# Two-layer four-branch model step with differential attention and paged decode

A Trainium2 kernel in Tile, and a series of changes to it. Each change is traced through the code, then its result is given.

For each layer, `drive` runs one projection after another on TensorE from weights that the `Ring` splits into high and low parts, and each PSUM result goes to an eviction function such as `ev_rope` or `ev_gate_d`. Attention, paged decode, pooling and layer normalisation are generators in `side`; `step_side` advances the front one between matmuls and `drain_side` empties the queue. SBUF and PSUM tiles come from tagged pools whose default is one slot per tag, so heads and phases reuse the slots of `e0` to `e7`, `od`, `ms`, `gd`, `s0` and `s1`. Data dependencies and slot releases are tracked automatically. SP, which issues the input and page loads, keeps its written order, while ready work on other engines may be reordered.

## The inputs

The reference program's inputs, by name, type and shape:

~~~text
x_prompt: float32 [1, 1024, 1024]
x_sample: float32 [8, 4, 1024]
cache_k: float32 [2, 80, 128, 4, 2, 64]
cache_v: float32 [2, 80, 128, 4, 128]
page_table: int32 [8, 8]
state_pool: float32 [2, 8, 15, 512]
state_sconv: float32 [2, 8, 2, 512]
state_cconv: float32 [2, 8, 30, 512]
c_prompt: float32 [1, 1024]
c_sample: float32 [8, 1024]
w_ada: float32 [2, 1024, 3072]
b_ada: float32 [2, 3072]
g_pre: float32 [2, 1024]
g_post: float32 [2, 1024]
w_in: float32 [2, 1024, 10752]
w_pool: float32 [2, 4, 128, 128]
pool_scale: float32 [2, 512]
w_sconv: float32 [2, 3, 512]
w_cconv: float32 [2, 31, 512]
b_cconv: float32 [2, 512]
g_cnorm: float32 [2, 512]
b_cnorm: float32 [2, 512]
lambda_qk: float32 [2, 4, 64]
g_subln: float32 [2, 128]
w_branch: float32 [2, 4, 512, 1024]
w_o: float32 [2, 1024, 1024]
~~~

## The kernel

This version passes the check below. Parts that the changes do not touch are left out, as marked.

~~~python
import math
from collections import deque
from contextlib import ExitStack
import concourse.bass as bass
import concourse.tile as tile
from concourse import mybir
from concourse._compat import with_exitstack
F32 = mybir.dt.float32
F32R = mybir.dt.float32r
BF16 = mybir.dt.bfloat16
I32 = mybir.dt.int32
AF = mybir.ActivationFunctionType
ALU = mybir.AluOpType
AX = mybir.AxisListType
P = 128
D = 1024
SEQ = 1024
DEPTH = 2
NB = 8
NT = 4
NS = NB * NT
T = SEQ + NS
TB = T // 3
NPR = SEQ - 2 * TB
KC = D // P
HD = 64
NH = 4
PAST = 1024
PAGE = 128
NPG = PAST // PAGE
NPOOL = NB * NPG + NB * NPG // 4
POOL_BUF = 15
EPS = 1e-6
NEG = -1e30
NV = 8
O_A, O_B, O_C, O_HB = 0, 512, 1024, 1536
O_VAL, O_GL = 2048, 2560
O_Q, O_K, O_V = 3072, 3584, 4096
O_MG, O_MRG = 4608, 6656
BR_A, BR_B, BR_C, BR_D = 0, 1, 2, 3
MERGE_ORDER = (BR_A, BR_B, BR_D, BR_C)
# ... lines 42 to 58 left out
UNITS = layer_units()
NU = len(UNITS)
NWO = 8
assert len(set(UNITS)) == NU == 108
VEC = {}
# ... lines 64 to 68 left out
NVEC = _o
CST = {}
# ... lines 71 to 74 left out
NCST = _o
@with_exitstack
def step_kernel(ctx, tc, xT, wst, wada, kc, vc, ptab, stp, sts, stc, cT, vecs, wpool, lamqk, cst, rope,
# ... lines 78 to 80 left out
    class Pool:
        def __init__(self, name, side=None, bufs=1, **kw):
            self.g = tc.tile_pool(name=name, bufs=bufs, side=side, **kw)
            self.p = self.g.__enter__()
        def __call__(self, tag, *dims, rows=P, bufs=None, dt=F32):
            return self.p.tile([rows, *dims], dt, tag=tag, name=f"{tag}_t", bufs=bufs)
        def close(self):
            self.g.__exit__(None, None, None)
    LEFT, RIGHT = "left", "right"
    def R(ap):
        return ap.bitcast(F32R)
# ... lines 92 to 104 left out
    GG = const("GG", KC, 9)
# ... lines 106 to 109 left out
    pt = const.p.tile([1, NB * NPG], I32, tag="pt", name="pt_t")
# ... lines 111 to 119 left out
    def mm():
        i = psm["i"]
        psm["i"] += 1
        if psm["M"] is not None and i % 5 >= 2:
            return psm["M"]("m2", 512, bufs=3)[:, 0:TB]
        return psA("mm", 512)[:, 0:TB]
    def ms(n=512):
        return psA("ms", 512)[:, 0:n]
    def cv(name, l, i=0, n=1):
        o, _ = VEC[name]
        return vec[:, l, o + i:o + i + n]
    def cc(name, rows=P):
        o, w = CST[name]
        return cs[:rows, o:o + w]
    ident = cc("ident")
    class Ring:
        def __init__(self, pool, nst, nhl):
            self.pool, self.nst, self.nhl = pool, nst, nhl
            self.q, self.fin, self.st, self.hl = [], [], {}, {}
            self.nd = self.ns = 0
        def add(self, src):
            self.q.append(src)
            self.fin.append(False)
            return len(self.q) - 1
        def pump(self, upto, eng=None):
            while True:
# ... lines 146 to 155 left out
                sc.activation(out=R(hi), in_=st, func=AF.Copy)
                (eng or ve).tensor_tensor(out=R(lo), in0=st, in1=hi, op=ALU.subtract)
                self.hl[i] = (hi, lo)
                self.ns += 1
        def get(self, i, k=KC):
            assert i in self.hl, (i, self.ns, self.nd)
            return self.hl[i]
        def done(self, i, eng=None, ahead=2):
            self.fin[i] = True
            del self.hl[i]
            self.pump(i + ahead, eng)
    NST, NHL = 2, 3
    rmain = Ring(wp, NST, NHL)
    def gemm(out, pairs, first=True, last=True, hook=None):
        n = len(pairs)
        for i, (lh, rh) in enumerate(pairs):
            te.matmul(out=out, lhsT=R(lh), rhs=R(rh), start=first and i == 0, stop=last and i == n - 1)
            if hook and i % 8 == 7 and i < n - 1:
                hook()
    def three(wh, wl, xh, xl, nk, c0, n):
        pr = []
        for k in range(nk):
            pr.append((wh[:, k], xh[:, k, c0:c0 + n]))
            pr.append((wh[:, k], xl[:, k, c0:c0 + n]))
            pr.append((wl[:, k], xh[:, k, c0:c0 + n]))
        return pr
    side, fill, later, nxt = deque(), deque(), deque(), deque()
    def step_side(n=1):
        for _ in range(n):
            while side:
                try:
                    next(side[0])
                    break
                except StopIteration:
                    side.popleft()
    def skip(n):
        for _ in range(n):
            yield
    def drain_side():
        while side:
            step_side()
    def step_fill(n):
        for _ in range(n):
            if fill:
                fill.popleft()[1]()
    def drain_fill(tag=None):
        while fill and (tag is None or any(t == tag for t, _ in fill)):
            fill.popleft()[1]()
    def after_item():
        while later:
            later.popleft()()
        while nxt:
            later.append(nxt.popleft())
    def flush():
        after_item()
        after_item()
# ... lines 212 to 234 left out
    def make_A(l):
        g = cv("g_pre", l, 0, 8).unsqueeze(2).to_broadcast([P, 8, 9])
        ve.scalar_tensor_tensor(out=Am, in0=modT[l][:, 8:16], scalar=1.0, in1=g, op0=ALU.add, op1=ALU.mult)
    def make_G(l):
        g = cv("g_post", l, 0, 8).unsqueeze(2).to_broadcast([P, 8, 9])
        ve.tensor_tensor(out=GG, in0=modT[l][:, 16:24], in1=g, op=ALU.mult)
    def samp(m):
        return m[:, :, 1:9].unsqueeze(2).to_broadcast([P, KC, NT, NB])
    def scols(ap):
        return ap.rearrange("p k (t b) -> p k t b", b=NB)
    def npr(b):
        return TB if b < 2 else NPR
    def rstd_of(ssq, out, scale, n=TB):
        pb = ms(n)
        te.matmul(out=pb, lhsT=ones, rhs=ssq, start=True, stop=True)
        sc.activation(out=out, in_=pb, func=AF.Sqrt, bias=epsc, scale=scale)
        ve.reciprocal(out=out, in_=out)
    def norm_stats(x, t, rs):
# ... lines 253 to 259 left out
        rstd_of(rs[:, 0], rs[:, 0], 1.0 / D)
    def norm_apply(l, b, x, t, rs, hh, hl):
        cl = slice(b * TB, (b + 1) * TB)
        n = npr(b)
# ... lines 264 to 298 left out
    def layer(l, pos, h, near, far):
        hh, hl, hpool = h
        vdone = [False] * NH
        def weights(i, n=P):
            return [w.rearrange("p (k n) -> p k n", n=n) for w in rmain.get(i)]
        def drive(units, sides=1, fills=(0,), order=None):
            items = order or [(u, b) for u in range(len(units)) for b in range(3)]
            left = {u: 3 for u in range(len(units))}
            for n, (u, b) in enumerate(items):
                key, ev = units[u]
                i = pos[key]
                wh, wl = weights(i)
                pb = mm()
                gemm(pb, three(wh, wl, hh, hl, KC, b * TB, TB), hook=step_side if sides else None)
                left[u] -= 1
                ev(b, pb)
                after_item()
                if left[u] == 0:
                    rmain.done(i)
                elif order:
                    rmain.pump(i + 2)
                if sides:
                    step_side()
                step_fill(fills[n % len(fills)])
        ep = Pool(f"ep{l}", near, reuse_waits="tile")
        psS = psm["S"] = Pool(f"psS{l}", space=bass.MemoryType.PSUM)
        knew, qsv = ep("knew", NH, NS), ep("qsv", NH, NS)
        vnew, gds = ep("vnew", NH, P, rows=NS), ep("gds", NH, NS)
        wn, fin, sqd, qf, rsd = ep("wn", P), ep("fin", 64), ep("sqd", 64), ep("qf", 64), ep("rsd", 64)
        sqs = ep("sqs", 256)
        qp_ = Pool(f"qp{l}", near, reuse_waits="tile")
        cosT, sinT = qp_("cos", T), qp_("sin", T)
        qh, ql, kh, kl = (qp_(n, SEQ) for n in ("qh", "ql", "kh", "kl"))
        vh, vl = qp_("vh", 8, P), qp_("vl", 8, P)
        gdt = {}
        sp.dma_start(out=cosT, in_=rope[0])
        sp.dma_start(out=sinT, in_=rope[1])
        def ev_rope(h, is_k):
            dh, dl = (kh, kl) if is_k else (qh, ql)
            st = {}
            def ev(b, pb):
                if b == 0:
                    t = qp_("rop", 4 * TB) if is_k or h else qp_("tbb", T)
                    st["t"] = t.rearrange("p (a b) -> p a b", b=TB)
                sw, rr = st["t"][:, 2 + b % (2 if is_k or h else 1)], st["t"][:, b % 2]
                c = slice(b * TB, (b + 1) * TB)
                for g in range(4):
                    sc.activation(out=sw[32 * (g ^ 1):32 * (g ^ 1) + 32], in_=pb[32 * g:32 * g + 32], func=AF.Copy)
                ve.tensor_tensor(out=rr, in0=pb, in1=cosT[:, c], op=ALU.mult)
                gp.tensor_tensor(out=sw, in0=sw, in1=sinT[:, c], op=ALU.mult)
                ve.tensor_tensor(out=rr, in0=rr, in1=sw, op=ALU.add)
                n = npr(b)
                cp = slice(b * TB, b * TB + n)
                sc.activation(out=R(dh[:, cp]), in_=rr[:, :n], func=AF.Copy)
                ve.tensor_tensor(out=R(dl[:, cp]), in0=rr[:, :n], in1=dh[:, cp], op=ALU.subtract)
                if is_k:
                    gp.dma_start(out=k_o[l, h, :, c], in_=rr)
                if b == 2:
                    sc.activation(out=(knew if is_k else qsv)[:, h], in_=rr[:, n:], func=AF.Copy)
            return ev
        def ev_v(h):
# ... lines 360 to 375 left out
            def ev(b, pb):
                if b == 0:
                    st["t"] = ep("ms", T)
                vcm = st["t"]
                c = slice(b * TB, (b + 1) * TB)
                sc.activation(out=vcm[:, c], in_=pb, func=AF.Copy)
                gp.dma_start(out=v_o[l, h, :, c], in_=vcm[:, c])
                nxt.append(tr((0, 2, 5)[b], (2, 5, 8)[b]))
            return ev
        def ev_gate_d(h):
            def ev(b, pb):
                if b == 0:
                    gdt[h] = qp_("gd", T)
                gd = gdt[h]
                th = qp_("bth", TB, bufs=2)
                sc.activation(out=th, in_=pb, func=AF.Tanh, scale=0.5)
                ve.scalar_tensor_tensor(out=gd[:, b * TB:(b + 1) * TB], in0=th, scalar=1.0, in1=pb, op0=ALU.add, op1=ALU.mult)
                if b == 2:
                    sc.activation(out=gds[:, h], in_=gd[:, SEQ:], func=AF.Copy)
            return ev
        def attn(h):
            E = [[ep(f"e{2 * i + j}", 1024) for j in range(2)] for i in range(2)]
            wt = [ep(f"e{4 + i}", 4, 256) for i in range(4)]
            od, msq = ep("od", 1056), ep("ms", T)
            def wtp(lo, k):
                return wt[2 * lo + k // 4][:, k % 4]
            def a_part(qb):
                n = (qb + 1) * P
                q0 = qb * P
                s = sml[:, qb % 4]
                S = [psS(f"s{j}", 1024) for j in range(2)]
                for j in range(2):
                    r = slice(64 * j, 64 * j + 64)
                    q1 = slice(q0, q0 + P)
                    for c0 in range(0, n, 512):
                        w = min(512, n - c0)
                        wp_ = max(w, 256)
                        out = S[j][:, c0:c0 + wp_]
                        ks = slice(c0, c0 + wp_)
                        gemm(out, [(qh[r, q1], kh[r, ks]), (qh[r, q1], kl[r, ks])], last=False)
                        if c0 + w == n:
                            te.matmul(out=S[j][:, q1], lhsT=identb, rhs=maskb, start=False, stop=False)
                        gemm(out, [(ql[r, q1], kh[r, ks])], first=False)
                    if j == 0:
                        yield
                for j in range(2):
                    ve.tensor_reduce(out=s[:, j:j + 1], in_=S[j][:, :n], axis=AX.X, op=ALU.max)
                    ve.tensor_scalar(out=s[:, 2 + j:3 + j], in0=s[:, j:j + 1], scalar1=-0.125, scalar2=None, op0=ALU.mult)
                for j in range(2):
                    sc.activation(out=E[qb % 2][j][:, :n], in_=S[j][:, :n], func=AF.Exp, bias=s[:, 2 + j:3 + j], scale=0.125,
                                  accum_out=s[:, 4 + j:5 + j])
                ve.reciprocal(out=s[:, 6:8], in_=s[:, 4:6])
                ve.tensor_scalar(out=s[:, 7:8], in0=s[:, 7:8], scalar1=nlam[l], scalar2=None, op0=ALU.mult)
                e0, e1 = E[qb % 2][0][:, :n], E[qb % 2][1][:, :n]
                ve.tensor_scalar(out=e0, in0=e0, scalar1=s[:, 6:7], scalar2=None, op0=ALU.mult)
                ve.scalar_tensor_tensor(out=e0, in0=e1, scalar=s[:, 7:8], in1=e0, op0=ALU.mult, op1=ALU.add)
            def t_part(qb):
                e0 = E[qb % 2][0]
                if qb % 2 == 0:
                    for lo in range(2):
                        gp.memset(wtp(lo, qb + 1)[:, 0:P], 0.0)
                c = slice((qb % 2) * P, (qb % 2) * P + P)
                for k0 in range(0, qb + 1, 4):
                    n = min(4, qb + 1 - k0)
                    pb = ms().rearrange("p (a b) -> p a b", b=P)
                    for k in range(n):
                        te.transpose(out=pb[:, k], in_=e0[:, (k0 + k) * P:(k0 + k + 1) * P], identity=ident)
                    hi, lo = wt[k0 // 4][:, :n, c], wt[2 + k0 // 4][:, :n, c]
                    sc.activation(out=R(hi), in_=pb[:, :n], func=AF.Copy)
                    ve.tensor_tensor(out=R(lo), in0=pb[:, :n], in1=hi, op=ALU.subtract)
            def pv(s):
                pb = ms(256)
                pr = []
                for k in range(2 * s + 2):
                    pr += [(vh[:, k], wtp(0, k)), (vh[:, k], wtp(1, k)), (vl[:, k], wtp(0, k))]
                gemm(pb, pr)
                sc.activation(out=od[:, s * 256:s * 256 + 256], in_=pb, func=AF.Copy)
                sc.activation(out=sqs, in_=pb, func=AF.Square)
            def stat(s):
                pb = ms(256)
                te.matmul(out=pb, lhsT=ones, rhs=sqs, start=True, stop=True)
                ve.tensor_copy(out=msq[:, s * 256:s * 256 + 256], in_=pb)
            for qb in range(10):
                if qb >= 4 and qb % 2 == 0:
                    pv(qb // 2 - 2)
                if qb >= 5 and qb % 2 == 1:
                    stat(qb // 2 - 2)
                if qb >= 2:
                    t_part(qb - 2)
                    yield
                if qb < 8:
                    yield from a_part(qb)
                    yield
            yield
            pv(3)
            yield
            yield
            stat(3)
            m, o = msq[:, :SEQ], od[:, :SEQ]
            sc.activation(out=m, in_=m, func=AF.Sqrt, bias=epsc, scale=1.0 / P)
            for i in range(4):
                c = slice(i * 256, i * 256 + 256)
                ve.reciprocal(out=m[:, c], in_=m[:, c])
                ve.tensor_tensor(out=o[:, c], in0=o[:, c], in1=m[:, c], op=ALU.mult)
                ve.scalar_tensor_tensor(out=o[:, c], in0=o[:, c], scalar=hv[:, l, 12:13], in1=gdt[h][:, c], op0=ALU.mult, op1=ALU.mult)
            gp.dma_start(out=ysp[2 * l + 1, h, :, 0:SEQ], in_=o)
        def decode(p):
            kst, khi, klo = ([ep(f"e{2 * j + i}", 1024) for i in range(2)] for j in range(3))
            kst.append(ep("od", 1056)[:, 0:1024])
            if p == 0:
                kst.append(qp_("gd", T)[:, 0:1024])
            qp = [ep(f"e{6 + i}", NB, P) for i in range(2)]
            S = [psS(f"s{x}", 1024) for x in range(2)]
            def load(i, pages, cache):
                for j, (b, pg) in enumerate(pages):
                    r = sp.value_load(pt[0:1, b * NPG + pg:b * NPG + pg + 1], min_val=0, max_val=NPOOL - 1)
                    sp.dma_start(out=kst[i % len(kst)][:, j * 256:(j + 1) * 256],
                                 in_=cache[l][bass.ds(r, 1), p].rearrange("a p n -> p (a n)"))
            def split(i):
                st, hi, lo = kst[i % len(kst)], khi[i % 2], klo[i % 2]
                sc.activation(out=R(hi), in_=st, func=AF.Copy)
                ve.tensor_tensor(out=R(lo), in0=st, in1=hi, op=ALU.subtract)
                return hi, lo
            def strided(t, rows, o, dims):
                f = t[rows]
                return bass.AP(tensor=f.tensor, offset=f.offset + o, ap=[f.ap[0], *dims])
            ktile = [[(b, 4 * hf + j) for j in range(4)] for b in range(NB) for hf in range(2)]
            vtile = [[(4 * bh + j, pg) for j in range(4)] for pg in range(NPG) for bh in range(2)]
            ns = len(kst)
            for i in range(ns):
                load(i, ktile[i], kc)
            for i in range(2):
                gp.memset(qp[i], 0.0)
                for j in range(2):
                    r = slice(64 * j, 64 * j + 64)
                    src = qsv[r, 2 * p + i].rearrange("p (t b) -> p b t", b=NB)
                    dst = [strided(qp[i], r, x * 64 + j * 32, [[132, 8], [1, 4]]) for x in range(2)]
                    sc.activation(out=R(dst[0]), in_=src, func=AF.Copy)
                    ve.tensor_tensor(out=R(dst[1]), in0=src, in1=dst[0], op=ALU.subtract)
            yield
            cur = {}
            def ahead(i, tiles, cache):
                if i < 16:
                    cur[i] = split(i)
                    if i + ns < 16:
                        load(i + ns, tiles[i + ns], cache)
            ahead(0, ktile, kc)
            yield
            ahead(1, ktile, kc)
            yield
            yield
            for i in range(16):
                b, hf = divmod(i, 2)
                parts = [t.rearrange("p (g x n) -> p g x n", g=4, x=2) for t in cur[i]]
                for x in range(2):
                    for n, w in enumerate(parts):
                        te.matmul(out=S[x][:, hf * 512:hf * 512 + 512], lhsT=R(qp[x][:, b]), rhs=R(w[:, :, x]),
                                  start=b == 0 and n == 0, stop=b == NB - 1 and n == 1)
                ahead(i + 2, ktile, kc)
                yield
            for x in range(2):
                sc.activation(out=R(khi[x][64:128]), in_=S[x][64:128, :], func=AF.Copy)
                sc.activation(out=kst[x][0:64], in_=S[x][0:64, :], func=AF.Copy)
            yield
            while not all(vdone[:2 * p + 3]):
                yield
            pt_ = ep("od", 1056)
            del kst[2]
            dsm = ep("ms", T)
            wd = dsm[:, 0:512].rearrange("p (x g n) -> p x g n", x=2, g=8)
            tmpd = dsm[:, 512:768].rearrange("p (g n) -> p g n", g=8)
            osb = dsm[:, 768:1024]
            pr = [pt_[64 * x:64 * x + 64] for x in range(2)]
            for x in range(2):
                for hf in range(2):
                    c = slice(hf * 512, hf * 512 + 512)
                    pb = ms()
                    te.matmul(out=pb, lhsT=R(shr[64:128]), rhs=R(khi[x][64:128, c]), start=True, stop=True)
                    ve.tensor_tensor(out=pr[x][:, c], in0=kst[x][0:64, c], in1=pb[:64], op=ALU.add)
            yield
            ns = len(kst) + 1
            kst.append(None)
            for i in range(ns - 1):
                load(i, vtile[i], vc)
            Sn_ = ms(64)
            for x in range(2):
                h = 2 * p + x
                gp.memset(qf, 0.0)
                for j in range(2):
# ... lines 565 to 567 left out
                Sn = Sn_[:64, 32 * x:32 * x + 32]
                te.matmul(out=Sn, lhsT=qf, rhs=knew[:, h], start=x == 0, stop=False, skip_group_check=True)
                te.matmul(out=Sn, lhsT=identb[:64, :64], rhs=maskdb, start=False, stop=x == 1, skip_group_check=True)
            for x in range(2):
                r = slice(64 * x, 64 * x + 64)
# ... lines 573 to 578 left out
                ve.reciprocal(out=s[:, 4:5], in_=s[:, 2:3])
                ve.tensor_tensor(out=s[:, 4:5], in0=s[:, 4:5], in1=lamrow[l][r], op=ALU.mult)
                ve.tensor_scalar(out=pe, in0=pe, scalar1=s[:, 4:5], scalar2=None, op0=ALU.mult)
            gp.memset(qp[0], 0.0)
            gp.memset(qp[1], 0.0)
            gp.memset(wn, 0.0)
            ahead(0, vtile, vc)
            yield
            ahead(1, vtile, vc)
            yield
            yield
            for x in range(2):
                pb = ms().rearrange("p (a b) -> p a b", b=64)
                idx = ident[64 * x:64 * x + 64, 64 * x:64 * x + 64]
                for i in range(8):
# ... lines 594 to 599 left out
                ve.tensor_tensor(out=wn[:NS, 32 * x:32 * x + 32], in0=pn[:, 0:32], in1=tmpd[:NS, 0], op=ALU.add)
            def pads(pg):
                w = qp[pg % 2]
                dst = [strided(w, slice(0, P), n * 64, [[32, 2], [132, 8], [1, 4]]) for n in range(2)]
                src = wd[:, :, pg].rearrange("p x (b q) -> p x b q", q=NT)
                sc.activation(out=R(dst[0]), in_=src, func=AF.Copy)
                ve.tensor_tensor(out=R(dst[1]), in0=src, in1=dst[0], op=ALU.subtract)
                return w
            kst[-1] = ep("od", 1056)[:, 0:1024]
            load(ns - 1, vtile[ns - 1], vc)
            nw = [pads(0), pads(1)]
            yield
            yield
            O = psS("s0", 1024)[:, 0:256]
            te.matmul(out=O, lhsT=wn[:NS], rhs=vnew[:, 2 * p:2 * p + 2].rearrange("p a b -> p (a b)"), start=True, stop=False)
            for i in range(16):
                pg, bh = divmod(i, 2)
                parts = cur[i]
                w = nw[pg % 2]
                for j in range(4):
                    b = 4 * bh + j
                    for n, v in enumerate(parts):
                        te.matmul(out=O, lhsT=R(w[:, b]), rhs=R(v[:, j * 256:(j + 1) * 256]), start=False,
                                  stop=i == 15 and j == 3 and n == 1)
                ahead(i + 2, vtile, vc)
                if bh and pg + 2 < NPG:
                    nw[pg % 2] = pads(pg + 2)
                yield
            sc.activation(out=osb, in_=O, func=AF.Copy)
            yield
            pb = ms(64)
            for x in range(2):
                te.matmul(out=pb[:, 32 * x:32 * x + 32], lhsT=osb[:, x * P:(x + 1) * P], rhs=cc("sel")[:, 32 * x:32 * x + 32],
                          start=x == 0, stop=x == 1, skip_group_check=True)
            sc.activation(out=fin, in_=pb, func=AF.Copy)
            sc.activation(out=sqd, in_=pb, func=AF.Square)
            yield
            rstd_of(sqd, rsd, 1.0 / P, 64)
            ve.tensor_tensor(out=fin, in0=fin, in1=rsd, op=ALU.mult)
            ve.scalar_tensor_tensor(out=fin, in0=fin, scalar=hv[:, l, 12:13],
                                    in1=gds[:, 2 * p:2 * p + 2].rearrange("p a b -> p (a b)"), op0=ALU.mult, op1=ALU.mult)
            for x in range(2):
                gp.dma_start(out=ysp[2 * l + 1, 2 * p + x, :, SEQ:], in_=fin[:, 32 * x:32 * x + 32])
        bt = {}
        def ub_cols(b):
            return [(slice(2 + b * TB, 2 + b * TB + npr(b)), slice(0, npr(b)))] + \
                ([(slice(1042, 1074), slice(NPR, TB))] if b == 2 else [])
        def ev_bc(c):
            def ev(b, pb):
                if b == 0:
                    bt["u"] = qp_("rop", 4 * TB)[:, :1074]
                    gp.memset(bt["u"][:, 0:2], 0.0)
                    sp.dma_start(out=bt["u"][:, 1026:1042], in_=sts[l, :, c])
                for d_, s_ in ub_cols(b):
                    sc.activation(out=bt["u"][:, d_], in_=pb[:, s_], func=AF.Copy)
            return ev
        def ev_bh(c):
            def ev(b, pb):
                u = bt["u"]
                if b == 0:
                    bt["t"] = qp_("tbb", T)
                t = bt["t"]
                for d_, s_ in ub_cols(b):
                    ve.tensor_tensor(out=u[:, d_], in0=u[:, d_], in1=pb[:, s_], op=ALU.mult)
                if b == 2:
                    gp.dma_start(out=sp_o[l, :, c], in_=u[:, 1024:1026])
                    gp.dma_start(out=ss_o[l, :, c], in_=u[:, 1058:1074])
                w = [cv("w_sconv", l, 4 * k + c) for k in range(3)]
                jobs = [(t[:, b * TB:b * TB + npr(b)], b * TB, 1)]
                if b == 2:
                    jobs.append((t[:, SEQ:], 1026, 8))
                for dst, o_, s_ in jobs:
                    n = dst.shape[1]
                    ve.tensor_scalar(out=dst, in0=u[:, o_:o_ + n], scalar1=w[0], scalar2=None, op0=ALU.mult)
                    for k in (1, 2):
                        ve.scalar_tensor_tensor(out=dst, in0=u[:, o_ + k * s_:o_ + k * s_ + n], scalar=w[k], in1=dst,
                                                op0=ALU.mult, op1=ALU.add)
            return ev
        def ev_bb(c):
            def ev(b, pb):
                t = bt["t"][:, b * TB:(b + 1) * TB]
                ve.tensor_tensor(out=t, in0=t, in1=pb, op=ALU.mult)
            return ev
        def ev_gate_b(c):
            def ev(b, pb):
                th = qp_("bth", TB, bufs=2)
                t = bt["t"][:, b * TB:(b + 1) * TB]
                sc.activation(out=th, in_=pb, func=AF.Tanh, scale=0.5)
                ve.scalar_tensor_tensor(out=th, in0=th, scalar=1.0, in1=pb, op0=ALU.add, op1=ALU.mult)
                ve.scalar_tensor_tensor(out=t, in0=th, scalar=0.5, in1=t, op0=ALU.mult, op1=ALU.mult)
                if b == 2:
                    gp.dma_start(out=ysp[2 * l, c], in_=bt["t"])
            return ev
        def win(o, i, ev):
            return (("in", o + i * P), ev)
        kvq = lambda h: [win(O_K, h, ev_rope(h, True)), win(O_V, h, ev_v(h)), win(O_Q, h, ev_rope(h, False))]
        mgd = lambda h: win(O_MG + BR_D * 512, h, ev_gate_d(h))
        mgb = lambda c: win(O_MG + BR_B * 512, c, ev_gate_b(c))
        uc_, uh, ub = (lambda c: win(O_C, c, ev_bc(c))), (lambda c: win(O_HB, c, ev_bh(c))), (lambda c: win(O_B, c, ev_bb(c)))
        psm["M"] = None
        drive(kvq(0), order=[(u, b) for b in range(2) for u in range(3)] + [(u, 2) for u in range(3)])
        side.append(attn(0))
        drive([mgd(0), uc_(0), uh(0), ub(0)])
        drain_side()
        drive(kvq(1))
        side.append(attn(1))
        drive([mgd(1), mgb(0), uc_(1), uh(1)])
        drain_side()
        side.append(decode(0))
        drive(kvq(2) + [ub(1), mgb(1)])
        drain_side()
        side.append(attn(2))
        drive([mgd(2), uc_(2), uh(2), ub(2)])
        drain_side()
        drive(kvq(3))
        side.append(attn(3))
        drive([mgd(3), mgb(2), uc_(3), uh(3)])
        drain_side()
        side.append(decode(1))
        vdone.append(True)
        drive([ub(3), mgb(3)])
        qp_.close()
        cpool = Pool(f"cp{l}", far, bufs=2, reuse_waits="tile")
        gpool = Pool(f"gp{l}", far, reuse_waits="tile")
        sg = gpool("sg", T)
        def ev_gl(c):
            def ev(b, pb):
                s = sg[:, b * TB:(b + 1) * TB]
                sc.activation(out=s, in_=pb, func=AF.Tanh, scale=0.5)
                gp.tensor_scalar(out=s, in0=s, scalar1=0.5, scalar2=0.5, op0=ALU.mult, op1=ALU.add)
            return ev
        def ev_val(c):
            st = {}
            def ev(b, pb):
                if b == 0:
                    drain_fill(c - 2)
                    st["u"] = cpool("uc", 1326)
                    gp.memset(st["u"][:, 0:30], 0.0)
                    sp.dma_start(out=st["u"][:, 1054:1294], in_=stc[l, :, c])
                u = st["u"]
                n = npr(b)
                s = sg[:, b * TB:(b + 1) * TB]
                ve.tensor_tensor(out=u[:, 30 + b * TB:30 + b * TB + n], in0=pb[:, :n], in1=s[:, :n], op=ALU.mult)
                if b == 2:
                    ve.tensor_tensor(out=u[:, 1294:1326], in0=pb[:, n:], in1=s[:, n:], op=ALU.mult)
                    gp.dma_start(out=cp_o[l, :, c], in_=u[:, 1024:1054])
                    gp.dma_start(out=cs_o[l, :, c], in_=u[:, 1086:1326])
                    conv(c, u)
            return ev
        def conv(c, u):
# ... lines 750 to 760 left out
            def tap(k):
                def f():
                    a = st["a"][:, 0:SEQ]
                    if k == 0:
                        ve.tensor_scalar(out=a, in0=u[:, 0:SEQ], scalar1=w(0), scalar2=cv("b_cconv", l, c), op0=ALU.mult, op1=ALU.add)
                    else:
                        ve.scalar_tensor_tensor(out=a, in0=u[:, k:k + SEQ], scalar=w(k), in1=a, op0=ALU.mult, op1=ALU.add)
                    if k == 30:
                        gp.dma_start(out=csp[l, c], in_=st["a"])
                return f
            fill.append((c, samples))
            for k in range(31):
                fill.append((c, tap(k)))
        FR = (1, 2)
        gl = lambda c: [win(O_GL, c, ev_gl(c)), win(O_VAL, c, ev_val(c))]
        drive(gl(0) + gl(1), 1, FR)
        drain_side()
        ep.close()
        psS.close()
        psm["S"] = None
        yp = Pool(f"yp{l}", near, reuse_waits="tile")
        yh, yl = yp("yh", 4, T), yp("yl", 4, T)
        psM = psm["M"] = Pool(f"psM{l}", space=bass.MemoryType.PSUM)
        mx = Pool(f"mx{l}", near, reuse_waits="tile")
        wps, wph, wpl = mx("wps", 512), mx("wph", 4, P), mx("wpl", 4, P)
        sp.dma_start(out=wps, in_=wpool[l])
        wps4 = wps.rearrange("p (g n) -> p g n", g=4)
        sc.activation(out=R(wph), in_=wps4, func=AF.Copy)
# ... lines 789 to 793 left out
            def ev(b, pb):
                g = ga[:, b * TB:(b + 1) * TB]
                sc.activation(out=g, in_=pb, func=AF.Tanh, scale=0.5)
                ve.scalar_tensor_tensor(out=g, in0=g, scalar=1.0, in1=pb, op0=ALU.add, op1=ALU.mult)
            return ev
        def ev_a(c):
            def ev(b, pb):
                if b == 0:
                    gp.memset(u_a[:, 0:15], 0.0)
                    sp.dma_start(out=u_a[:, 1039:1159], in_=stp[l, :, c])
                n = npr(b)
                sc.activation(out=u_a[:, 15 + b * TB:15 + b * TB + n], in_=pb[:, :n], func=AF.Copy)
                if b == 2:
                    sc.activation(out=u_a[:, 1159:1191], in_=pb[:, n:], func=AF.Copy)
                    gp.dma_start(out=pp_o[l, :, c], in_=u_a[:, 1024:1039])
                    gp.dma_start(out=ps_o[l, :, c], in_=u_a[:, 1071:1191])
                    side.append(pool(c))
            return ev
        def pool(c):
            cur, lo = u_a, 0
            for m in range(c + 1):
# ... lines 815 to 817 left out
                a0 = 1039 + 8 * lo
                gp.tensor_tensor(out=nx[:, lo:1039], in0=cur[:, lo:1039], in1=cur[:, lo - st:1039 - st], op=ALU.add)
                gp.tensor_tensor(out=nx[:, a0:1191], in0=cur[:, a0:1191], in1=cur[:, a0 - 8 * st:1191 - 8 * st], op=ALU.add)
                cur = nx
            o_, _ = CST["ptab"]
            gp.tensor_tensor(out=cur[:, 15:30], in0=cur[:, 15:30], in1=cs[:, o_ + 15 * c:o_ + 15 * c + 15], op=ALU.mult)
            for (d0, d1), s0 in (((0, SEQ), 15), ((SEQ, T), 1159)):
                n = d1 - d0
                ve.scalar_tensor_tensor(out=d32[:, d0:d1], in0=cur[:, s0:s0 + n], scalar=1.0 / (2 << c), in1=u_a[:, s0:s0 + n],
                                        op0=ALU.mult, op1=ALU.subtract)
            sc.activation(out=R(dh), in_=d32, func=AF.Copy)
            ve.tensor_tensor(out=R(dl), in0=d32, in1=dh, op=ALU.subtract)
            for _ in range(3 * min(3 + c, 5)):
                yield
            for b in range(3):
                pb = ms(TB)
                cl = slice(b * TB, (b + 1) * TB)
                gemm(pb, [(wph[:, c], dh[:, cl]), (wph[:, c], dl[:, cl]), (wpl[:, c], dh[:, cl])])
                g = ga[:, cl]
                ve.scalar_tensor_tensor(out=g, in0=pb, scalar=hv[:, l, c:c + 1], in1=g, op0=ALU.mult, op1=ALU.mult)
                sc.activation(out=R(yh[:, c, cl]), in_=g, func=AF.Copy)
                ve.tensor_tensor(out=R(yl[:, c, cl]), in0=g, in1=yh[:, c, cl], op=ALU.subtract)
            yield
        mga = lambda c: win(O_MG + BR_A * 512, c, ev_gate_a(c))
        ua = lambda c: win(O_A, c, ev_a(c))
        def aa(c):
            drain_side()
            drive([mga(c), ua(c)], 1, FR)
# ... lines 846 to 872 left out
        def ev_mrg(th):
            def ev(b, pb):
                sc.activation(out=th[:, b * TB:(b + 1) * TB], in_=pb, func=AF.Tanh, scale=0.5)
            return ev
        def reload(c, which):
            r = lnp("rld", T, bufs=2)
            sp.dma_start(out=r, in_=ysp[2 * l + which, c])
            sc.activation(out=R(yh[:, c]), in_=r, func=AF.Copy)
            ve.tensor_tensor(out=R(yl[:, c]), in0=r, in1=yh[:, c], op=ALU.subtract)
        def layernorm():
            for b in range(3):
                cl = slice(b * TB, (b + 1) * TB)
                x, t = lnp("lx", 4, TB), lnp("lt", 4, TB)
                s1, s2 = lnp("ls1", TB), lnp("ls2", TB)
                sp.dma_start(out=x, in_=csp[l, :, :, cl].rearrange("c p n -> p c n"))
                yield from skip(6)
                ve.tensor_reduce(out=s1, in_=x.rearrange("p k n -> p n k"), axis=AX.X, op=ALU.add)
                yield from skip(3)
                pb = ms(TB)
                te.matmul(out=pb, lhsT=ones, rhs=s1, start=True, stop=True)
                ve.scalar_tensor_tensor(out=x, in0=pb.unsqueeze(1).to_broadcast([P, 4, TB]), scalar=-1.0 / 512, in1=x,
                                        op0=ALU.mult, op1=ALU.add)
                sc.activation(out=t, in_=x, func=AF.Square)
                ve.tensor_reduce(out=s2, in_=t.rearrange("p k n -> p n k"), axis=AX.X, op=ALU.add)
                yield from skip(6)
                rstd_of(s2, s2, 1.0 / 512)
                ve.tensor_tensor(out=x, in0=x, in1=s2.unsqueeze(1).to_broadcast([P, 4, TB]), op=ALU.mult)
                for c in range(4):
                    sc.activation(out=t[:, c], in_=x[:, c], func=AF.Tanh, bias=hv[:, l, 8 + c:9 + c], scale=hv[:, l, 4 + c:5 + c])
                    ve.tensor_scalar(out=x[:, c], in0=x[:, c], scalar1=cv("g_cnorm", l, c), scalar2=cv("b_cnorm", l, c),
                                     op0=ALU.mult, op1=ALU.add)
                ve.scalar_tensor_tensor(out=x, in0=t, scalar=1.0, in1=x, op0=ALU.add, op1=ALU.mult)
                gp.dma_start(out=csp[l, :, :, cl].rearrange("c p n -> p c n"), in_=x)
                yield from skip(3)
        def ev_gate_c(c):
            st = {}
            def ev(b, pb):
                if b == 0:
                    st["x"] = lnp("rld", T, bufs=2)
                    sp.dma_start(out=st["x"], in_=csp[l, c])
                cl = slice(b * TB, (b + 1) * TB)
                th = lnp("ls1", TB) if b % 2 else lnp("ls2", TB)
                x = st["x"][:, cl]
                sc.activation(out=th, in_=pb, func=AF.Tanh, scale=0.5)
                ve.scalar_tensor_tensor(out=th, in0=th, scalar=1.0, in1=pb, op0=ALU.add, op1=ALU.mult)
                ve.scalar_tensor_tensor(out=x, in0=th, scalar=0.25, in1=x, op0=ALU.mult, op1=ALU.mult)
                sc.activation(out=R(yh[:, c, cl]), in_=x, func=AF.Copy)
                ve.tensor_tensor(out=R(yl[:, c, cl]), in0=x, in1=yh[:, c, cl], op=ALU.subtract)
            return ev
# ... lines 922 to 981 left out
        for b in range(3):
# ... lines 983 to 1006 left out
            if not last:
# ... lines 1008 to 1011 left out
                norm_apply(l + 1, b, xb, ob, rs1[:, 0], nh[0], nh[1])
            else:
                gp.dma_start(out=y_o[b], in_=xb)
        op.close()
        psM.close()
        psm["M"] = None
        hpool.close()
        return None if last else nh
    with tc.manual_schedule(engines={mybir.EngineType.SP}):
        h0 = Pool("h0", LEFT, reuse_waits="tile")
        h = (h0("hh", KC, T), h0("hl", KC, T), h0)
        su = Pool("su", LEFT, reuse_waits="tile")
        ct, ct2 = su("ct", KC, 9), su("ct2", KC, 9)
        sp.dma_start(out=ct, in_=cT)
        sp.dma_start(out=cs, in_=cst)
        r0 = Ring(su, 5, 3)
        for n in range(4):
# ... lines 1029 to 1076 left out
_OUT_SHAPES = [
# ... lines 1078 to 1081 left out
def _consts():
    import numpy as np
    c = np.zeros((P, NCST), np.float32)
    def put(name, a):
        o, w = CST[name]
        c[:a.shape[0], o:o + w] = a
# ... lines 1088 to 1104 left out
    put("ptab", np.tile(np.array(pt, np.float32).reshape(1, 60), (P, 1)))
# ... lines 1106 to 1110 left out
    rope = np.stack([np.tile(cos, (4, 1)), np.concatenate([-sin, sin, -sin, sin], 0)])
# ... lines 1112 to 1152 left out
def _unlayout(o):
    import numpy as np
    yt = o[0].transpose(0, 3, 2, 1).reshape(T, D)
    y_p = yt[:SEQ].reshape(1, SEQ, D)
    y_s = yt[SEQ:].reshape(NT, NB, D).transpose(1, 0, 2)
    k, v = o[1], o[2]
    k_p = k[..., :SEQ].reshape(DEPTH, 1, NH, 2, HD, SEQ).transpose(0, 1, 5, 2, 3, 4)
    k_s = k[..., SEQ:].reshape(DEPTH, NH, 2, HD, NT, NB).transpose(0, 5, 4, 1, 2, 3)
    v_p = v[..., :SEQ].reshape(DEPTH, 1, NH, P, SEQ).transpose(0, 1, 4, 2, 3)
    v_s = v[..., SEQ:].reshape(DEPTH, NH, P, NT, NB).transpose(0, 4, 3, 1, 2)
    pr = [a.transpose(0, 3, 2, 1).reshape(DEPTH, 1, a.shape[3], 512) for a in o[3:6]]
    sa = [a.reshape(DEPTH, P, 4, a.shape[3] // NB, NB).transpose(0, 4, 3, 2, 1).reshape(DEPTH, NB, a.shape[3] // NB, 512)
          for a in o[6:9]]
    return tuple(np.ascontiguousarray(a) for a in (y_p, y_s, k_p, v_p, *pr, k_s, v_s, *sa))
_INS = ["xT", "wst", "wada", "kc", "vc", "ptab", "stp", "sts", "stc", "cT", "vecs", "wpool", "lamqk", "cst", "rope"]
def kernel(**inputs):
    import numpy as _np
    import concourse.bacc as _bacc
    import concourse.tile as _tile
    from concourse import mybir as _mybir
    from concourse.bass_utils import run_bass_kernel_spmd as _run
    laid = _layout({n: _np.asarray(a) for n, a in inputs.items()})
    nc = _bacc.Bacc("TRN2", target_bir_lowering=False, num_devices=1)
    arrays, args = {}, []
    for name in _INS:
        a = _np.ascontiguousarray(laid[name])
        arrays[f"in_{name}_dram"] = a
        args.append(nc.dram_tensor(f"in_{name}_dram", a.shape, _mybir.dt.from_np(a.dtype), kind="ExternalInput").ap())
    for i, shape in enumerate(_OUT_SHAPES):
        args.append(nc.dram_tensor(f"out_{i}_dram", shape, F32, kind="ExternalOutput").ap())
    with _tile.TileContext(nc, schedule_with_timeline_sim=True) as tc:
        step_kernel(tc, *args)
    r = _run(nc, [arrays], core_ids=[0])
    return _unlayout([r.results[0][f"out_{i}_dram"] for i in range(len(_OUT_SHAPES))])
~~~

## The check

Each version is built for the chip and then run in the instruction-level simulator with its race detector on. The run must end, and the outputs must be finite and agree with the reference within bounds. A version can fail by a data race (a PSUM bank conflict among them), a semaphore race, a deadlock, NaN or inf, wrong values, a read of memory that it has not written, or a refusal by the build. The simulator fills memory that was never written with NaN and refuses most reads of bytes that still belong to an earlier tile. Tile gives a tile its slot at its first write; tiles of one tag take their slots in the order in which the code first writes them, while other ready work may be reordered; a deadlock over slots is found when the kernel is built.

## Change 1, to the kernel above

~~~diff
--- before.py
+++ after.py
@@ -330,7 +330,7 @@
         cosT, sinT = qp_("cos", T), qp_("sin", T)
         qh, ql, kh, kl = (qp_(n, SEQ) for n in ("qh", "ql", "kh", "kl"))
         vh, vl = qp_("vh", 8, P), qp_("vl", 8, P)
-        gdt = {}
+        gd = qp_("gd", T)
         sp.dma_start(out=cosT, in_=rope[0])
         sp.dma_start(out=sinT, in_=rope[1])
         def ev_rope(h, is_k):
@@ -342,8 +342,10 @@
                     st["t"] = t.rearrange("p (a b) -> p a b", b=TB)
                 sw, rr = st["t"][:, 2 + b % (2 if is_k or h else 1)], st["t"][:, b % 2]
                 c = slice(b * TB, (b + 1) * TB)
-                for g in range(4):
-                    sc.activation(out=sw[32 * (g ^ 1):32 * (g ^ 1) + 32], in_=pb[32 * g:32 * g + 32], func=AF.Copy)
+                sc.activation(out=rr, in_=pb, func=AF.Copy)
+                halves = [t.rearrange("(a g p) n -> g a p n", a=2, g=2) for t in (sw, rr)]
+                for g in range(2):
+                    sc.dma_start(out=halves[0][g], in_=halves[1][1 - g])
                 ve.tensor_tensor(out=rr, in0=pb, in1=cosT[:, c], op=ALU.mult)
                 gp.tensor_tensor(out=sw, in0=sw, in1=sinT[:, c], op=ALU.mult)
                 ve.tensor_tensor(out=rr, in0=rr, in1=sw, op=ALU.add)
@@ -384,9 +386,6 @@
             return ev
         def ev_gate_d(h):
             def ev(b, pb):
-                if b == 0:
-                    gdt[h] = qp_("gd", T)
-                gd = gdt[h]
                 th = qp_("bth", TB, bufs=2)
                 sc.activation(out=th, in_=pb, func=AF.Tanh, scale=0.5)
                 ve.scalar_tensor_tensor(out=gd[:, b * TB:(b + 1) * TB], in0=th, scalar=1.0, in1=pb, op0=ALU.add, op1=ALU.mult)
@@ -477,7 +476,7 @@
                 c = slice(i * 256, i * 256 + 256)
                 ve.reciprocal(out=m[:, c], in_=m[:, c])
                 ve.tensor_tensor(out=o[:, c], in0=o[:, c], in1=m[:, c], op=ALU.mult)
-                ve.scalar_tensor_tensor(out=o[:, c], in0=o[:, c], scalar=hv[:, l, 12:13], in1=gdt[h][:, c], op0=ALU.mult, op1=ALU.mult)
+                ve.scalar_tensor_tensor(out=o[:, c], in0=o[:, c], scalar=hv[:, l, 12:13], in1=gd[:, c], op0=ALU.mult, op1=ALU.mult)
             gp.dma_start(out=ysp[2 * l + 1, h, :, 0:SEQ], in_=o)
         def decode(p):
             kst, khi, klo = ([ep(f"e{2 * j + i}", 1024) for i in range(2)] for j in range(3))
@@ -1017,7 +1016,7 @@
         psm["M"] = None
         hpool.close()
         return None if last else nh
-    with tc.manual_schedule(engines={mybir.EngineType.SP}):
+    with tc.manual_schedule():
         h0 = Pool("h0", LEFT, reuse_waits="tile")
         h = (h0("hh", KC, T), h0("hl", KC, T), h0)
         su = Pool("su", LEFT, reuse_waits="tile")
@@ -1180,7 +1179,7 @@
         args.append(nc.dram_tensor(f"in_{name}_dram", a.shape, _mybir.dt.from_np(a.dtype), kind="ExternalInput").ap())
     for i, shape in enumerate(_OUT_SHAPES):
         args.append(nc.dram_tensor(f"out_{i}_dram", shape, F32, kind="ExternalOutput").ap())
-    with _tile.TileContext(nc, schedule_with_timeline_sim=True) as tc:
+    with _tile.TileContext(nc) as tc:
         step_kernel(tc, *args)
     r = _run(nc, [arrays], core_ids=[0])
     return _unlayout([r.results[0][f"out_{i}_dram"] for i in range(len(_OUT_SHAPES))])
~~~

The change keeps one `gd` tile for all heads, swaps the rope halves through `rr` with two DMAs instead of four copies, and schedules every engine manually without the timeline simulation. Two things are to be checked: whether the DMAs between `halves` move the intended partitions before `rr` is overwritten, and whether the shared `gd` still owns its slot at every use around `decode(0)`'s `qp_("gd", T)`.

`"(a g p) n -> g a p n"` addresses partition 64a + 32g + p, so each DMA fills rows 64a + 32g of `sw` from rows 64a + 32(1 - g) of `rr`, the pairing of the four copies. Tracking puts the copy into `rr` before both DMAs and the `cosT` product after them. Each view still has `p`, a step of one partition, behind `a`. The Trainium skill's page "DMA: Bandwidth & Descriptors" states that a DMA takes the partition from dim 0 only, so a chip would misplace these rows. The next fault is met while building.

Tag `gd` of pool `qp_` has one slot. The shared `gd` takes it at head 0's gate and is accessed until `attn(3)`. `decode(0)` makes a second `gd` tile `kst[3]`, and its first write, `load(3, ktile[3], kc)`, waits for that slot. `split(3)` on `ve` waits for this load. Under `manual_schedule()`, `attn(2)`'s multiply by `gd[:, c]` stands behind `split(3)` on `ve`, and the slot is released only after that multiply. The circle is closed.

Verdict: it deadlocks.

Result: the version deadlocked.

~~~text
DeadlockException: Deadlock detected!
Tile gd_t_2630 (needed by I-2764, InstDMACopy from kernel.py::491) is waiting for a slot of tag 'gd' of pool 'qp0' (bufs=1); all of that tag's slots are held by gd_t_489.
If the tiles on a line above must be live at the same time, raise bufs= for their tag or give some of them another tag.
  line 1182, in kernel: with _tile.TileContext(nc) as tc:
~~~

## Change 2, to the kernel above

~~~diff
--- before.py
+++ after.py
@@ -894,7 +894,8 @@
                                         op0=ALU.mult, op1=ALU.add)
                 sc.activation(out=t, in_=x, func=AF.Square)
                 ve.tensor_reduce(out=s2, in_=t.rearrange("p k n -> p n k"), axis=AX.X, op=ALU.add)
-                yield from skip(6)
+                yield
+                yield
                 rstd_of(s2, s2, 1.0 / 512)
                 ve.tensor_tensor(out=x, in0=x, in1=s2.unsqueeze(1).to_broadcast([P, 4, TB]), op=ALU.mult)
                 for c in range(4):
@@ -903,7 +904,7 @@
                                      op0=ALU.mult, op1=ALU.add)
                 ve.scalar_tensor_tensor(out=x, in0=t, scalar=1.0, in1=x, op0=ALU.add, op1=ALU.mult)
                 gp.dma_start(out=csp[l, :, :, cl].rearrange("c p n -> p c n"), in_=x)
-                yield from skip(3)
+                yield
         def ev_gate_c(c):
             st = {}
             def ev(b, pb):
@@ -1017,7 +1018,7 @@
         psm["M"] = None
         hpool.close()
         return None if last else nh
-    with tc.manual_schedule(engines={mybir.EngineType.SP}):
+    with tc.manual_schedule():
         h0 = Pool("h0", LEFT, reuse_waits="tile")
         h = (h0("hh", KC, T), h0("hl", KC, T), h0)
         su = Pool("su", LEFT, reuse_waits="tile")
@@ -1180,7 +1181,7 @@
         args.append(nc.dram_tensor(f"in_{name}_dram", a.shape, _mybir.dt.from_np(a.dtype), kind="ExternalInput").ap())
     for i, shape in enumerate(_OUT_SHAPES):
         args.append(nc.dram_tensor(f"out_{i}_dram", shape, F32, kind="ExternalOutput").ap())
-    with _tile.TileContext(nc, schedule_with_timeline_sim=True) as tc:
+    with _tile.TileContext(nc) as tc:
         step_kernel(tc, *args)
     r = _run(nc, [arrays], core_ids=[0])
     return _unlayout([r.results[0][f"out_{i}_dram"] for i in range(len(_OUT_SHAPES))])
~~~

The change shortens two waits in `layernorm`, puts every engine under `manual_schedule()` and drops the timeline simulation. Two things are to be checked: whether every engine, taking its instructions in written order, gets each tile's slot without waiting on a later instruction of its own, and whether `ev_gate_c` loads `csp[l, c]` and takes `ls1` and `ls2` only after `layernorm` has finished with them.

`ev_gate_d(h)` takes a fresh `gd` at `b == 0`, and `drain_side()` writes out `attn(h)`'s last reads before the next taker. Five `gd` tiles (heads 0 and 1, `decode(0)`, heads 2 and 3) use one slot, each first written after the previous one's last access. In `decode`, `split(14)` is the last key read of `kst[2]` and precedes `pt_`; `kst[-1] = ep("od", 1056)[:, 0:1024]` follows the work on `pe`; `S[x]` is copied out before `O = psS("s0", 1024)[:, 0:256]`. The slots of `e0` to `e7` change hands only across `drain_side()`, and `decode` takes `ms` only after its `vdone` loop. Slot waits and data waits thus name earlier-written instructions, and fixed engine order adds only such waits. The earliest unfinished instruction can always run.

`ev_gate_c(c)` loads all `T` columns of `csp[l, c]`, so for the kernel above to be right that load is written after all three `layernorm` stores. The third store now comes after 35 yields instead of 51, so it moves only earlier, and the uses of `s1` and `s2` before it stay ahead too. The first `lx` load, which no yield precedes, already needs all four chunks that `tap(30)` stores whole, so the later loads cannot overtake those stores.

Verdict: it passes the check.

Result: the version passed the check.

## Change 3, to the kernel above

~~~diff
--- before.py
+++ after.py
@@ -513,26 +513,22 @@
                     sc.activation(out=R(dst[0]), in_=src, func=AF.Copy)
                     ve.tensor_tensor(out=R(dst[1]), in0=src, in1=dst[0], op=ALU.subtract)
             yield
-            cur = {}
-            def ahead(i, tiles, cache):
-                if i < 16:
-                    cur[i] = split(i)
-                    if i + ns < 16:
-                        load(i + ns, tiles[i + ns], cache)
-            ahead(0, ktile, kc)
-            yield
-            ahead(1, ktile, kc)
-            yield
+            cur = split(0)
+            load(2, ktile[2], kc)
             yield
             for i in range(16):
                 b, hf = divmod(i, 2)
-                parts = [t.rearrange("p (g x n) -> p g x n", g=4, x=2) for t in cur[i]]
+                parts = [t.rearrange("p (g x n) -> p g x n", g=4, x=2) for t in cur]
+                if i + 1 < 16:
+                    cur = split(i + 1)
+                    if i + 3 < 16:
+                        load(i + 3, ktile[i + 3], kc)
                 for x in range(2):
                     for n, w in enumerate(parts):
                         te.matmul(out=S[x][:, hf * 512:hf * 512 + 512], lhsT=R(qp[x][:, b]), rhs=R(w[:, :, x]),
                                   start=b == 0 and n == 0, stop=b == NB - 1 and n == 1)
-                ahead(i + 2, ktile, kc)
-                yield
+                if i % 2:
+                    yield
             for x in range(2):
                 sc.activation(out=R(khi[x][64:128]), in_=S[x][64:128, :], func=AF.Copy)
                 sc.activation(out=kst[x][0:64], in_=S[x][0:64, :], func=AF.Copy)
@@ -540,7 +536,6 @@
             while not all(vdone[:2 * p + 3]):
                 yield
             pt_ = ep("od", 1056)
-            del kst[2]
             dsm = ep("ms", T)
             wd = dsm[:, 0:512].rearrange("p (x g n) -> p x g n", x=2, g=8)
             tmpd = dsm[:, 512:768].rearrange("p (g n) -> p g n", g=8)
@@ -553,9 +548,7 @@
                     te.matmul(out=pb, lhsT=R(shr[64:128]), rhs=R(khi[x][64:128, c]), start=True, stop=True)
                     ve.tensor_tensor(out=pr[x][:, c], in0=kst[x][0:64, c], in1=pb[:64], op=ALU.add)
             yield
-            ns = len(kst) + 1
-            kst.append(None)
-            for i in range(ns - 1):
+            for i in range(2):
                 load(i, vtile[i], vc)
             Sn_ = ms(64)
             for x in range(2):
@@ -582,9 +575,8 @@
             gp.memset(qp[0], 0.0)
             gp.memset(qp[1], 0.0)
             gp.memset(wn, 0.0)
-            ahead(0, vtile, vc)
-            yield
-            ahead(1, vtile, vc)
+            cur = split(0)
+            load(2, vtile[2], vc)
             yield
             yield
             for x in range(2):
@@ -605,26 +597,26 @@
                 sc.activation(out=R(dst[0]), in_=src, func=AF.Copy)
                 ve.tensor_tensor(out=R(dst[1]), in0=src, in1=dst[0], op=ALU.subtract)
                 return w
-            kst[-1] = ep("od", 1056)[:, 0:1024]
-            load(ns - 1, vtile[ns - 1], vc)
-            nw = [pads(0), pads(1)]
-            yield
+            nw = pads(0)
             yield
             O = psS("s0", 1024)[:, 0:256]
             te.matmul(out=O, lhsT=wn[:NS], rhs=vnew[:, 2 * p:2 * p + 2].rearrange("p a b -> p (a b)"), start=True, stop=False)
             for i in range(16):
                 pg, bh = divmod(i, 2)
-                parts = cur[i]
-                w = nw[pg % 2]
+                parts, w = cur, nw
+                if i + 1 < 16:
+                    cur = split(i + 1)
+                    if i + 3 < 16:
+                        load(i + 3, vtile[i + 3], vc)
+                    if bh:
+                        nw = pads(pg + 1)
                 for j in range(4):
                     b = 4 * bh + j
                     for n, v in enumerate(parts):
                         te.matmul(out=O, lhsT=R(w[:, b]), rhs=R(v[:, j * 256:(j + 1) * 256]), start=False,
                                   stop=i == 15 and j == 3 and n == 1)
-                ahead(i + 2, vtile, vc)
-                if bh and pg + 2 < NPG:
-                    nw[pg % 2] = pads(pg + 2)
-                yield
+                if i % 2:
+                    yield
             sc.activation(out=osb, in_=O, func=AF.Copy)
             yield
             pb = ms(64)
@@ -706,7 +698,7 @@
         drive([mgd(1), mgb(0), uc_(1), uh(1)])
         drain_side()
         side.append(decode(0))
-        drive(kvq(2) + [ub(1), mgb(1)])
+        drive(kvq(2) + [ub(1), mgb(1)], sides=2)
         drain_side()
         side.append(attn(2))
         drive([mgd(2), uc_(2), uh(2), ub(2)])
@@ -717,7 +709,7 @@
         drain_side()
         side.append(decode(1))
         vdone.append(True)
-        drive([ub(3), mgb(3)])
+        drive([ub(3), mgb(3)], sides=2)
         qp_.close()
         cpool = Pool(f"cp{l}", far, bufs=2, reuse_waits="tile")
         gpool = Pool(f"gp{l}", far, reuse_waits="tile")
@@ -773,7 +765,7 @@
                 fill.append((c, tap(k)))
         FR = (1, 2)
         gl = lambda c: [win(O_GL, c, ev_gl(c)), win(O_VAL, c, ev_val(c))]
-        drive(gl(0) + gl(1), 1, FR)
+        drive(gl(0) + gl(1), 2, FR)
         drain_side()
         ep.close()
         psS.close()
@@ -827,7 +819,7 @@
                                         op0=ALU.mult, op1=ALU.subtract)
             sc.activation(out=R(dh), in_=d32, func=AF.Copy)
             ve.tensor_tensor(out=R(dl), in0=d32, in1=dh, op=ALU.subtract)
-            for _ in range(3 * min(3 + c, 5)):
+            for _ in range(min(3 + c, 5)):
                 yield
             for b in range(3):
                 pb = ms(TB)
@@ -885,9 +877,10 @@
                 x, t = lnp("lx", 4, TB), lnp("lt", 4, TB)
                 s1, s2 = lnp("ls1", TB), lnp("ls2", TB)
                 sp.dma_start(out=x, in_=csp[l, :, :, cl].rearrange("c p n -> p c n"))
-                yield from skip(6)
+                yield
+                yield
                 ve.tensor_reduce(out=s1, in_=x.rearrange("p k n -> p n k"), axis=AX.X, op=ALU.add)
-                yield from skip(3)
+                yield
                 pb = ms(TB)
                 te.matmul(out=pb, lhsT=ones, rhs=s1, start=True, stop=True)
                 ve.scalar_tensor_tensor(out=x, in0=pb.unsqueeze(1).to_broadcast([P, 4, TB]), scalar=-1.0 / 512, in1=x,
~~~

The change replaces `decode`'s two-step lookahead with splits one tile ahead and loads three ahead, removes the `od` handover in `kst`, and alters several yields and `sides` values. Two things are to be checked: whether each `split(i)` finds tile `i` in `kst[i % len(kst)]`, and whether every `kst` entry used in the value phase still owns its slot once `pt_` takes tag `od`.

For `p == 0`, `kst` holds four entries, `e0`, `e1`, `od` and `gd`; for `p == 1` it holds the first three. In the key loop `load(i + 3, ktile[i + 3], kc)` is written after `split(i + 1)`. It overwrites tile i - 1 with four entries and tile i with three, and both are already split. A repeated load of tile 2 or 3 brings the same bytes, so each key split finds its tile.

`del kst[2]` is gone, so `kst[2]` stays the first `od` tile, and `load(2, vtile[2], vc)` and `split(2)` use it in the value phase. `pt_ = ep("od", 1056)` is a second tile of a one-slot tag, first written by `ve.tensor_tensor(out=pr[x][:, c], in0=kst[x][0:64, c], in1=pb[:64], op=ALU.add)`. That add waits for the first `od` to be released, hence for `load(2, vtile[2], vc)`. SP keeps written order, so that load stands behind `load(0, vtile[0], vc)`. `load(0, vtile[0], vc)` overwrites `kst[0]`, which the add reads, so it waits for the add. Add, slot, tile 2's load, tile 0's load and add form a circle, and the build deadlocks.

Verdict: it deadlocks.

Result: the version deadlocked.

~~~text
DeadlockException: Deadlock detected!
Tile e6_t_4896 (needed by I-4978, InstMemset from kernel.py::436) is waiting for a slot of tag 'e6' of pool 'ep0' (bufs=1); all of that tag's slots are held by e6_t_2644.
Tile e7_t_4897 (needed by I-5241, InstMemset from kernel.py::436) is waiting for a slot of tag 'e7' of pool 'ep0' (bufs=1); all of that tag's slots are held by e7_t_2645.
Tile e4_t_4894 (needed by I-4977, InstMemset from kernel.py::436) is waiting for a slot of tag 'e4' of pool 'ep0' (bufs=1); all of that tag's slots are held by e4_t_2640.
Tile e5_t_4895 (needed by I-5240, InstMemset from kernel.py::436) is waiting for a slot of tag 'e5' of pool 'ep0' (bufs=1); all of that tag's slots are held by e5_t_2641.
[cut]
~~~

## Change 4, on top of change 2

~~~diff
--- before.py
+++ after.py
@@ -773,7 +773,7 @@
                 fill.append((c, tap(k)))
         FR = (1, 2)
         gl = lambda c: [win(O_GL, c, ev_gl(c)), win(O_VAL, c, ev_val(c))]
-        drive(gl(0) + gl(1), 1, FR)
+        drive(gl(0) + gl(1), 2, FR)
         drain_side()
         ep.close()
         psS.close()
@@ -827,7 +827,7 @@
                                         op0=ALU.mult, op1=ALU.subtract)
             sc.activation(out=R(dh), in_=d32, func=AF.Copy)
             ve.tensor_tensor(out=R(dl), in0=d32, in1=dh, op=ALU.subtract)
-            for _ in range(3 * min(3 + c, 5)):
+            for _ in range(min(3 + c, 5)):
                 yield
             for b in range(3):
                 pb = ms(TB)
@@ -885,17 +885,17 @@
                 x, t = lnp("lx", 4, TB), lnp("lt", 4, TB)
                 s1, s2 = lnp("ls1", TB), lnp("ls2", TB)
                 sp.dma_start(out=x, in_=csp[l, :, :, cl].rearrange("c p n -> p c n"))
-                yield from skip(6)
+                yield
+                yield
                 ve.tensor_reduce(out=s1, in_=x.rearrange("p k n -> p n k"), axis=AX.X, op=ALU.add)
-                yield from skip(3)
+                yield
                 pb = ms(TB)
                 te.matmul(out=pb, lhsT=ones, rhs=s1, start=True, stop=True)
                 ve.scalar_tensor_tensor(out=x, in0=pb.unsqueeze(1).to_broadcast([P, 4, TB]), scalar=-1.0 / 512, in1=x,
                                         op0=ALU.mult, op1=ALU.add)
                 sc.activation(out=t, in_=x, func=AF.Square)
                 ve.tensor_reduce(out=s2, in_=t.rearrange("p k n -> p n k"), axis=AX.X, op=ALU.add)
-                yield
-                yield
+                yield from skip(6)
                 rstd_of(s2, s2, 1.0 / 512)
                 ve.tensor_tensor(out=x, in0=x, in1=s2.unsqueeze(1).to_broadcast([P, 4, TB]), op=ALU.mult)
                 for c in range(4):
@@ -904,7 +904,7 @@
                                      op0=ALU.mult, op1=ALU.add)
                 ve.scalar_tensor_tensor(out=x, in0=t, scalar=1.0, in1=x, op0=ALU.add, op1=ALU.mult)
                 gp.dma_start(out=csp[l, :, :, cl].rearrange("c p n -> p c n"), in_=x)
-                yield
+                yield from skip(3)
         def ev_gate_c(c):
             st = {}
             def ev(b, pb):
@@ -1018,7 +1018,7 @@
         psm["M"] = None
         hpool.close()
         return None if last else nh
-    with tc.manual_schedule():
+    with tc.manual_schedule(engines={mybir.EngineType.SP}):
         h0 = Pool("h0", LEFT, reuse_waits="tile")
         h = (h0("hh", KC, T), h0("hl", KC, T), h0)
         su = Pool("su", LEFT, reuse_waits="tile")
@@ -1181,7 +1181,7 @@
         args.append(nc.dram_tensor(f"in_{name}_dram", a.shape, _mybir.dt.from_np(a.dtype), kind="ExternalInput").ap())
     for i, shape in enumerate(_OUT_SHAPES):
         args.append(nc.dram_tensor(f"out_{i}_dram", shape, F32, kind="ExternalOutput").ap())
-    with _tile.TileContext(nc) as tc:
+    with _tile.TileContext(nc, schedule_with_timeline_sim=True) as tc:
         step_kernel(tc, *args)
     r = _run(nc, [arrays], core_ids=[0])
     return _unlayout([r.results[0][f"out_{i}_dram"] for i in range(len(_OUT_SHAPES))])
~~~

The change restores SP-only manual scheduling and the timeline simulation, passes `sides=2` to one `drive`, cuts the yields in `pool` and redistributes those in `layernorm`. Two things are to be checked: whether `pool(c)`, with fewer yields, still finishes with `u_a`, `ga` and `dh` before they are rewritten, and whether SP's written order lets each `lx` load from `csp` proceed without waiting on a later SP instruction.

`ev_a(c)` appends `pool(c)` at `b == 2`, the sixth and last item of `drive([mga(c), ua(c)], 1, FR)`, so `ga` and `u_a` are fully written before it starts. The yields ahead of its products fall from 9, 12, 15, 15 to 3, 4, 5, 5 for c = 0 to 3. They do not guard the buffers: `aa(c)` opens with `drain_side()`, so the previous `pool` has its last access to `u_a`, `ga` and `dh` written before the next `mga`, `ua` and `pool` rewrite them. `drive` only tests whether `sides` is nonzero, so `sides=2` steps as 1 does.

Block b's `lx` load on SP waits for the previous block's `x`, whose last reader is a `gp.dma_start` written earlier. That store goes back through `rstd_of` and `s1` to the previous `lx` load, an earlier SP instruction. The `csp` bytes come from `gp` stores, also written earlier. No load therefore waits on a later SP instruction. Yields 2, 1, 6, 3 total 12 per block, as 6, 3, 2, 1 do in the version it starts from; loads stay after 0, 12 and 24 yields, and the third store moves from 35 yields to 33, still ahead of `ev_gate_c`'s load.

Verdict: it passes the check.

Result: the version passed the check.

## Change 5, to the kernel above

~~~diff
--- before.py
+++ after.py
@@ -330,7 +330,7 @@
         cosT, sinT = qp_("cos", T), qp_("sin", T)
         qh, ql, kh, kl = (qp_(n, SEQ) for n in ("qh", "ql", "kh", "kl"))
         vh, vl = qp_("vh", 8, P), qp_("vl", 8, P)
-        gdt = {}
+        gd = qp_("gd", T)
         sp.dma_start(out=cosT, in_=rope[0])
         sp.dma_start(out=sinT, in_=rope[1])
         def ev_rope(h, is_k):
@@ -384,9 +384,6 @@
             return ev
         def ev_gate_d(h):
             def ev(b, pb):
-                if b == 0:
-                    gdt[h] = qp_("gd", T)
-                gd = gdt[h]
                 th = qp_("bth", TB, bufs=2)
                 sc.activation(out=th, in_=pb, func=AF.Tanh, scale=0.5)
                 ve.scalar_tensor_tensor(out=gd[:, b * TB:(b + 1) * TB], in0=th, scalar=1.0, in1=pb, op0=ALU.add, op1=ALU.mult)
@@ -477,7 +474,7 @@
                 c = slice(i * 256, i * 256 + 256)
                 ve.reciprocal(out=m[:, c], in_=m[:, c])
                 ve.tensor_tensor(out=o[:, c], in0=o[:, c], in1=m[:, c], op=ALU.mult)
-                ve.scalar_tensor_tensor(out=o[:, c], in0=o[:, c], scalar=hv[:, l, 12:13], in1=gdt[h][:, c], op0=ALU.mult, op1=ALU.mult)
+                ve.scalar_tensor_tensor(out=o[:, c], in0=o[:, c], scalar=hv[:, l, 12:13], in1=gd[:, c], op0=ALU.mult, op1=ALU.mult)
             gp.dma_start(out=ysp[2 * l + 1, h, :, 0:SEQ], in_=o)
         def decode(p):
             kst, khi, klo = ([ep(f"e{2 * j + i}", 1024) for i in range(2)] for j in range(3))
@@ -1017,7 +1014,7 @@
         psm["M"] = None
         hpool.close()
         return None if last else nh
-    with tc.manual_schedule(engines={mybir.EngineType.SP}):
+    with tc.manual_schedule():
         h0 = Pool("h0", LEFT, reuse_waits="tile")
         h = (h0("hh", KC, T), h0("hl", KC, T), h0)
         su = Pool("su", LEFT, reuse_waits="tile")
@@ -1180,7 +1177,7 @@
         args.append(nc.dram_tensor(f"in_{name}_dram", a.shape, _mybir.dt.from_np(a.dtype), kind="ExternalInput").ap())
     for i, shape in enumerate(_OUT_SHAPES):
         args.append(nc.dram_tensor(f"out_{i}_dram", shape, F32, kind="ExternalOutput").ap())
-    with _tile.TileContext(nc, schedule_with_timeline_sim=True) as tc:
+    with _tile.TileContext(nc) as tc:
         step_kernel(tc, *args)
     r = _run(nc, [arrays], core_ids=[0])
     return _unlayout([r.results[0][f"out_{i}_dram"] for i in range(len(_OUT_SHAPES))])
~~~

The change allocates one `gd` tile for all heads in place of `gdt`, puts every engine under `manual_schedule()` and drops the timeline simulation. Two things are to be checked: whether `gd` still owns its slot at every access, given that `decode(0)` requests `qp_("gd", T)` for `kst`, and whether each engine's written order never makes an instruction wait on a later one of that engine.

`Pool` defaults to `bufs=1`, so tag `gd` of `qp_` has one slot. The shared tile takes it at `mgd(0)`'s first write. Four heads write it three times each and read it in four multiplies each; heads 2 and 3, with six writes and eight multiplies, are written after `decode(0)`. The release depends on all of them. For `p == 0`, `decode` appends `qp_("gd", T)[:, 0:1024]` as `kst[3]`, so `ns` is 4, and `load(3, ktile[3], kc)` is the first write of a second tile. It waits for that release.

`split(3)`, called through `ahead(i + 2, ktile, kc)` at `i == 1`, reads `kst[3]` with a subtract on `ve`, so it waits for the load. `drain_side()` empties `decode(0)` before `drive([mgd(2), uc_(2), uh(2), ub(2)])`, so head 2's gate writes and multiplies are written after that subtract. With `manual_schedule()`, `ve` cannot pass it. The subtract waits on the load, the load on the slot, and the slot on `ve` instructions behind the subtract. The circle is closed, and it is found when the kernel is built.

Verdict: it deadlocks.

Result: the version deadlocked.

~~~text
DeadlockException: Deadlock detected!
Tile gd_t_2642 (needed by I-2776, InstDMACopy from kernel.py::489) is waiting for a slot of tag 'gd' of pool 'qp0' (bufs=1); all of that tag's slots are held by gd_t_489.
If the tiles on a line above must be live at the same time, raise bufs= for their tag or give some of them another tag.
  line 1180, in kernel: with _tile.TileContext(nc) as tc:
~~~
